# A change to a kernel

A Trainium2 kernel in raw Bass. Each change is traced through the code before it is run; then its result is given, and at the end why.

## The inputs

From the reference program:

~~~python
D_MODEL = 1024
BATCH = 1
SEQ = 512
DEPTH = 1
HG_HEADS = 4
HG_DK = 128
HG_DV = 128
HG_K = HG_HEADS * HG_DK
HG_V = HG_HEADS * HG_DV
HG_CHUNK = 64
NSA_HEADS = 8
NSA_KV = 2
NSA_DH = 64
NSA_HPG = NSA_HEADS // NSA_KV
NSA_Q = NSA_HEADS * NSA_DH
NSA_KVW = NSA_KV * NSA_DH
CMP_BLOCK = 32
CMP_STRIDE = 16
CMP_HID = 128
SEL_BLOCK = 64
SEL_TOPK = 8
WINDOW = 512
Q_BLOCK = 128
FORCE_BONUS = 1000.0
REL_BUCKETS = 32
REL_MAX_DIST = 1024
D_FF = 4 * D_MODEL
EPS = 1e-6
NEG_BIG = -1e30
_SPLITS = (HG_K, HG_K, HG_V, HG_V, NSA_Q, NSA_KVW, NSA_KVW, NSA_KVW, NSA_KVW, NSA_KVW, NSA_KVW, 3 * NSA_HEADS, D_MODEL, D_MODEL)
IN_COLS = sum(_SPLITS)
kernel_name = "hybrid_hgrn2_nsa_block"
_drawn_inputs = setup_inputs
def setup_inputs(seed: int = 0) -> dict:
    key = jax.random.key(seed)
    ks = jax.random.split(key, 17)
    f32 = jnp.float32
    def nrm(k, shape, scale):
        return jax.random.normal(k, shape, f32) * scale
    def gain(k, shape):
        return 1.0 + 0.02 * jax.random.normal(k, shape, f32)
    return {
        "x": nrm(ks[0], (BATCH, SEQ, D_MODEL), 1.0),
        "rel_bias": nrm(ks[1], (REL_BUCKETS, NSA_HEADS), 0.5),
        "hg_lb_logits": nrm(ks[2], (DEPTH, HG_K), 0.5),
        "norm_mix": gain(ks[3], (DEPTH, D_MODEL)),
        "w_in": nrm(ks[4], (DEPTH, D_MODEL, IN_COLS), D_MODEL ** -0.5),
        "hg_out_gain": gain(ks[5], (DEPTH, HG_DV)),
        "nsa_qk_gain": gain(ks[6], (DEPTH, 4, NSA_DH)),
        "cmp_pos": nrm(ks[7], (DEPTH, 2, CMP_BLOCK, NSA_DH), 0.02),
        "cmp_w1": nrm(ks[8], (DEPTH, 2, CMP_BLOCK * NSA_DH, CMP_HID), (CMP_BLOCK * NSA_DH) ** -0.5),
        "cmp_b1": nrm(ks[9], (DEPTH, 2, CMP_HID), 0.01),
        "cmp_w2": nrm(ks[10], (DEPTH, 2, CMP_HID, NSA_DH), CMP_HID ** -0.5),
        "w_branch_a": nrm(ks[11], (DEPTH, HG_V, D_MODEL), HG_V ** -0.5),
        "w_branch_b": nrm(ks[12], (DEPTH, NSA_Q, D_MODEL), NSA_Q ** -0.5),
        "w_out": nrm(ks[13], (DEPTH, D_MODEL, D_MODEL), D_MODEL ** -0.5),
        "norm_mlp": gain(ks[14], (DEPTH, D_MODEL)),
        "w_up": nrm(ks[15], (DEPTH, D_MODEL, D_FF), D_MODEL ** -0.5),
        "w_down": nrm(ks[16], (DEPTH, D_FF, D_MODEL), 0.5 * D_FF ** -0.5),
    }
def setup_inputs(seed=0):
    import zlib
    import numpy as np
    out = dict(_drawn_inputs(seed))
    spreads = {}
    factors = {'norm_mix': 3.583,
     'hg_out_gain': 7.643,
     'nsa_qk_gain': 8.0,
     'cmp_pos': 35.0,
     'cmp_b1': 57.837,
     'norm_mlp': 15.783,
     'rel_bias': 5.58}
    for name, (base, spread) in spreads.items():
        noise = np.random.default_rng([zlib.crc32(name.encode()), seed]).standard_normal(out[name].shape)
        drawn = base * np.exp(spread * noise) if base else spread * noise
        out[name] = jnp.asarray(drawn.astype(out[name].dtype))
    for name, factor in factors.items():
        out[name] = (out[name] * factor).astype(out[name].dtype)
    return out
~~~

## The kernel

This version passes the check below. Parts that the changes do not touch are left out, as marked.

~~~python
from contextlib import ExitStack
import numpy as np
import concourse.bass as bass
from concourse import mybir
F32 = mybir.dt.float32
F32R = mybir.dt.float32r
U8 = mybir.dt.uint8
ACT = mybir.ActivationFunctionType
ALU = mybir.AluOpType
AX_X = mybir.AxisListType.X
P = 128
D = 1024
S = 512
# ... lines 14 to 18 left out
NCMP = 31
# ... lines 20 to 50 left out
def build_block(nc, xT, w, oh, masks, ident_in, small_in, w2, rel, scratch, skewed, out):
    with ExitStack() as ctx:
        base = (nc.sbuf_base + 31) // 32 * 32
        def at(name, kb, shape, dt=F32):
            return nc.alloc_sbuf_tensor_at(name, shape, dt, offset=base + int(kb * 1024))
        def sem(name):
            return ctx.enter_context(nc.semaphore(name))
        ones = at("ones", 0, [P, P])
        pair_ones = at("pair_ones", 0.5, [P, P])
        ident = at("ident", 1, [P, P])
        mask = at("mask", 1.5, [P, 6 * 256], U8)
        mask_f = at("mask_f", 190.5, [P, 5 * 16 + 32])
        small = at("small", 3.75, [P, 128])
        g_mix, g_mlp = small[:, 0:8], small[:, 8:16]
        g_hg, g_q, g_kc, g_ks, g_kw, b1_k, b1_v = (small[:, n:n + 1] for n in range(16, 23))
        pos_k, pos_v = small[:, 23:39], small[:, 39:55]
        eps = small[:, 64:65]
        r_tok, minus_r_tok = small[:, 68:72], small[:, 72:76]
        hhi = at("hhi", 4.5, [P, KT, S], F32R)
        hlo = at("hlo", 20.5, [P, KT, S], F32R)
        wraw = at("wraw", 36.5, [P, NRAW, CW])
        wsp = at("wsp", 52.5, [P, 2, NSPLIT, CW], F32R)
        whi, wlo = wsp[:, 0], wsp[:, 1]
        x0 = at("x0", 68.5, [P, KT, S])
        xsq = at("xsq", 84.5, [P, KT, S])
        q_raw = at("q_raw", 68.5, [P, HG, S])
        q_dec = at("q_dec", 76.5, [P, HG, S])
        k_dec = at("k_dec", 84.5, [P, HG, S])
        f = at("f", 92.5, [P, HG, S])
        e = at("e", 100.5, [P, HG, S])
        tot = at("tot", 100.5, [P, HG * S])
        sc = at("sc", 108.5, [P, HG, 10, P])
        near = at("near", 156.5, [P, 16, 32])
        v_i = at("v_i", 128.5, [P, ST, S])
        gs = at("gs", 136.5, [P, HG, S])
        oahi = at("oahi", 144.5, [P, HG, S], F32R)
        oalo = at("oalo", 152.5, [P, HG, S], F32R)
        qn = at("qn", 160.5, [P, 4, S])
        ksn = at("ksn", 168.5, [P, S])
        kwn = at("kwn", 170.5, [P, S])
        v_sw = at("v_sw", 172.5, [P, ST, 256])
        kc_raw = at("kc_raw", 176.5, [P, S])
        vc_raw = at("vc_raw", 178.5, [P, S])
        sq = at("sq", 180.5, [P, 2, S])
        rstd = at("rstd", 184.5, [P, 2, S])
        tmp = at("tmp", 188.5, [P, S])
        oblo = at("oblo", 190.5, [P, 4, S], F32R)
        pt_low = [at("pt_low0", 186.5, [P, 2, 2, 256]), at("pt_low1", 198.5, [P, 2, 2, 256])]
        pt_high = [at("pt_high0", 116.5, [P, 2, 4, 256]), at("pt_high1", 178.5, [P, 2, 4, 256])]
        cst = at("cst", 204.5, [P, 336])
# ... lines 101 to 107 stand in the diff
        p_last = [at("p_last0", 202.5, [P, S]), at("p_last1", 1.5, [P, S])]
        obhi = at("obhi", 136.5, [P, 4, S], F32R)
        vc = at("vc", 176.5, [P, 2, DH])
        pc = at("pc", 177, [P, 256])
        pcT = [at("pcT0", 96.5, [P, S]), at("pcT1", 98.5, [P, S])]
        x2 = at("x2", 100.5, [P, KT, S])
        uhi = at("uhi", 116.5, [P, UP_T, S], F32R)
        ulo = at("ulo", 148.5, [P, UP_T, S], F32R)
        ghi = at("ghi", 68.5, [P, KT, S], F32R)
        glo = at("glo", 84.5, [P, KT, S], F32R)
        r_ring = at("r_ring", 4.5, [P, 2, S])
        u_ring = at("u_ring", 8.5, [P, 2, S])
        t_ring = at("t_ring", 12.5, [P, 2, S])
        gate3 = cst[:, 0:96].rearrange("p (t c) -> p t c", t=ST)
        sums = cst[:, 96:104].rearrange("p (r g) -> p r g", r=4)
        rinv = cst[:, 104:112].rearrange("p (r g) -> p r g", r=4)
        mins = small[:, 80:88].rearrange("p (r g) -> p r g", r=4)
        mc, sumc, okc = (cst[:, n:n + 8] for n in (112, 120, 128))
        wcs = [cst[:, 136:144], small[:, 96:104]]
        w2_k, w2_v = cst[:, 144:272], cst[:, 272:336]
        relx = at("relx", 198.5, [33, NH])
        ohs = at("ohs", 199.5, [33, TW])
        line = at("line", 202.5, [NH, TW - 128])
        line2 = at("line2", 198.75, [NH, 128])
        hid = at("hid", 202.5, [P, 8, 64])
        gel = [hid[:, 6, :], hid[:, 4, :]]
        fold = at("fold", 3, [P, 64])
        hraw = at("hraw", 178.5, [P, 256])
        kcn = at("kcn", 4.25, [P, 32])
        bank = [ctx.enter_context(nc.psum_tensor(f"bank{n}", [P, 512], F32)) for n in range(8)]
        w_landed = [sem(f"w_landed{n}") for n in range(NRAW)]
        w_split = sem("w_split")
        w_open = sem("w_open")
        w_hi = sem("w_hi")
        w_used = sem("w_used")
        x_in = [sem(f"x_in{n}") for n in range(4)]
        consts_in, small_landed = sem("consts_in"), sem("small_landed")
        bias_line = sem("bias_line")
        line_out = sem("line_out")
        skew_out = sem("skew_out")
        bias_in = sem("bias_in")
        x_again = sem("x_again")
        set_up = sem("set_up")
        lines_copied = sem("lines_copied")
        y_read = sem("y_read")
        gs_raw = sem("gs_raw")
        free = [sem("bank0_read"), sem("bank1_read")]
        stat_in = sem("stat_in")
        stat_out = sem("stat_out")
        rs_ready = sem("rs_ready")
        rs_used = sem("rs_used")
        act_step = sem("act_step")
        dve_step = sem("dve_step")
        x_hi, x_lo, h_hi = sem("x_hi"), sem("x_lo"), sem("h_hi")
        half_split = sem("half_split")
        tok_stat, tok_rs = sem("tok_stat"), sem("tok_rs")
        first_out, gs_out = sem("first_out"), sem("gs_out")
        blocks_in = sem("blocks_in")
        g_lo = sem("g_lo")
        f_exp, kq_ready = sem("f_exp"), sem("kq_ready")
# ... lines 168 to 174 stand in the diff
        o_free = sem("o_free")
        g_sig = sem("g_sig")
        gs_ready = sem("gs_ready")
# ... lines 178 to 184 stand in the diff
        cs_done, cs_shift, cp_ready, cp_scaled, cpT_done, cpT_copied = (
            sem(n) for n in ("cs_done", "cs_shift", "cp_ready", "cp_scaled", "cpT_done", "cpT_copied"))
        s_done = [sem("s_done0"), sem("s_done1")]
        s_shift = [sem("s_shift0"), sem("s_shift1")]
        p_scaled = [sem("p_scaled0"), sem("p_scaled1")]
        t_done = [sem("t_done0"), sem("t_done1")]
        pt_ready = [sem("pt_ready0"), sem("pt_ready1")]
        pv_done = [sem("pv_done0"), sem("pv_done1")]
        p_exp, w_ready, ob_hi, ob_lo = (sem(n) for n in ("p_exp", "w_ready", "ob_hi", "ob_lo"))
        gate_sig = sem("gate_sig")
        mix_f, mix_hi, mix_lo = sem("mix_f"), sem("mix_hi"), sem("mix_lo")
        x2_ready, x2_sq, sq_sum = sem("x2_ready"), sem("x2_sq"), sem("sq_sum")
        relu_d, u_t, u_f, u_hi, u_lo = (sem(n) for n in ("relu_d", "u_t", "u_f", "u_hi", "u_lo"))
        y_ready, y_out = sem("y_ready"), sem("y_out")
        users = ["f2", "q2", "f3", "q3"]
        users = users + ["kc", "vc", "ks", "kw", "st_ks", "nq0", "st_kw", "nq1", "st_q0", "nq2", "st_q1",
                 "nq3", "st_q2", "st_q3", "g0", "g1", "g2", "cmp_k", "g3", "st_kc", "ga0", "st_o0", "cmp_v"]
        for h in range(1, HG):
            users += [f"ga{h}", f"st_o{h}"]
        users += ["ga4", "ga5", "ga6", "ga7", "gb0", "gb1"]
        users += ["pad1"] * (len(users) % 2)
        for n in range(2, KT):
            users += [f"gb{n}", f"pad{n}"]
        N_PADS = sum(name.startswith("pad") for name in users)
        FIRST_PAD = next(name for name in users if name.startswith("pad"))
        users += [f"wo{n}" for n in range(KT)]
        USE = {name: n for n, name in enumerate(users)}
        U0 = len(users)
        def bank_of(name):
            return bank[USE[name] % 2]
        def score_bank(t, g):
            return bank[((2, 3), (1, 7))[t % 2][g]]
        def p_tile(t, g, n):
            return p_ring[:, t % 4, g, 0:n] if t % 4 < 3 else p_last[g][:, 0:n]
        block = ctx.enter_context(nc.Block())
        @block.sync
        def _(sp):
            def load(c, slot):
                sp.dma_start(wraw[:, slot, :], w[c]).then_inc(w_landed[slot], 16)
            load(0, 0)
            for n in range(4):
                sp.dma_start(x0[:, 2 * n:2 * n + 2, :], xT[:, 2 * n:2 * n + 2, :]).then_inc(x_in[n], 16)
# ... lines 227 to 235 left out
        def _(pool):
            def split(c, raw, two):
                pool.tensor_scalar(whi[:, two, :], wraw[:, raw, :], 1.0, 0.0, ALU.mult, ALU.add).then_inc(w_hi, 1)
                pool.wait_ge(w_hi, c + 1)
                pool.tensor_tensor(wlo[:, two, :], wraw[:, raw, :], whi[:, two, :].bitcast(F32),
                                   ALU.subtract).then_inc(w_split, 1)
# ... lines 242 to 248 left out
            for half in range(2):
                c = slice(512 * half, 512 * half + 512)
                pool.tensor_scalar(whi[:, 1, c], wraw[:, 1, c], 1.0, 0.0, ALU.mult, ALU.add).then_inc(
                    half_split, 1)
                pool.wait_ge(half_split, 2 * half + 1)
                pool.tensor_tensor(wlo[:, 1, c], wraw[:, 1, c], whi[:, 1, c].bitcast(F32), ALU.subtract).then_inc(
# ... lines 255 to 285 left out
        def _(pe):
# ... lines 287 to 339 left out
            pe.wait_ge(set_up, 3)
# ... lines 341 to 394 left out
            def near_level(n):
# ... lines 396 to 398 left out
                for h in range(HG):
                    for t in range(ST):
                        c = (4 * h + t) * 16
                        for j in range(4):
                            at_ = slice(t * P + 32 * j, t * P + 32 * j + 32)
                            right = q_dec[:, h, at_].rearrange("p (n two m) -> p n two m", two=2, m=m)
# ... lines 405 to 437 left out
                            c = (h % 2) * 256 + j * P
                            last = pe.matmul(to[:, c:c + P], k_dec[:, h, 2 * j * P:2 * j * P + P],
                                             q_dec[:, h, (2 * j + 1) * P:(2 * j + 2) * P], start=True, stop=True)
                    last.then_inc(sc_done, 1)
            def level_256():
                pe.wait_ge(decayed, 9)
                for h in range(HG):
                    to = sc_bank() if h < 2 else bank[h]
                    for j in range(2):
                        last = pe.matmul(to[:, 256 * j:256 * j + 256], k_dec[:, h, j * P:j * P + P],
                                         q_dec[:, h, 256:512], start=True, stop=True)
                    last.then_inc(sc_done, 1)
            project("kc")
            own(0)
            project("vc")
            own(1)
            project("ks")
            near_level(0)
            project("kw")
            stat("st_ks", pair_ones[:], sq[:, 0, :])
            near_level(1)
            project("nq0")
            stat("st_kw", pair_ones[:], sq[:, 1, :])
            near_level(2)
            project("nq1")
            stat("st_q0", pair_ones[:], sq[:, 0, :])
            near_level(3)
            project("nq2")
            stat("st_q1", pair_ones[:], sq[:, 1, :])
            near_level(4)
            project("nq3")
            stat("st_q2", pair_ones[:], sq[:, 0, :])
            level_32()
            pe.wait_ge(tok_copied, 4)
            parts = token_major(["m0", "m1", "m2"], NM, MCOLS)
            next(parts)
            stat("st_q3", pair_ones[:], sq[:, 1, :])
            level_64()
            next(parts)
            level_128()
            next(parts)
# ... lines 479 to 485 stand in the diff
                    n = 8 * half + i
                    last = pe.matmul(bank[4 + j][:, 0:256].rearrange("p (two h) -> p two h", two=2),
                                     xsp[j][:, n].rearrange("p two c -> p (two c)"),
                                     wsp[:, :, slot, i * P:i * P + P], start=n == 0, stop=n == 15)
                last.then_inc(w_used, 1)
            def fold_hidden(j):
                pe.wait_ge(set_up, 4)
                pe.wait_ge(hraw_ready, j + 1)
                for part in range(2):
                    last = pe.matmul(bank[4 + j][:, 256:320], hraw[:, part * P:part * P + P], fold[:],
                                     start=part == 0, stop=part == 1)
                last.then_inc(folded, 1)
            def mixed_values(h):
                to = bank[2 + h]
                for n, (s_t, t0, blk, nb) in enumerate(
                        [(0, 0, 0, 1), (0, 1, 4, 1), (0, 2, 6, 2), (1, 1, 1, 1), (1, 2, 8, 2), (2, 2, 2, 1),
                         (2, 3, 5, 1), (3, 3, 3, 1)]):
                    last = pe.matmul(to[:, t0 * P:(t0 + nb) * P], v_i[:, s_t, h * P:h * P + P],
                                     sc[:, h, blk:blk + nb, :].rearrange("p b t -> p (b t)"),
                                     start=n == 0, stop=n == 7, skip_group_check=True)
                last.then_inc(o_done, 1)
            project("g0")
            pe.wait_ge(tok_copied, 8)
            hidden(0, 0)
            level_256()
            project("g1")
            hidden(0, 1)
            for n in range(2):
                pe.wait_ge(sc_kept[n], 8)
            pe.wait_ge(near_placed, 1)
            mixed_values(0)
            fold_hidden(0)
            project("g2")
            hidden(1, 0)
            mixed_values(1)
            pe.wait_ge(gel_ready, 1)
            to = claim("cmp_k")
            pe.matmul(to[:, 0:64], w2_k, gel[0], start=True, stop=True).then_inc(cmp_out, 1)
            project("g3")
            hidden(1, 1)
            stat("st_kc", pair_ones[:], hid[:, 7, :], 64)
# ... lines 527 to 549 left out
            def c_scores(qb):
                if qb:
                    pe.wait_ge(cs_shift, qb)
                for i in range(4):
                    for g in range(2):
                        q_, rows = q_tile(4 * g + i, qb)
                        last = pe.matmul(bank[2 + g][:, 32 * i:32 * i + NCMP], q_, kcn[rows, 0:NCMP], start=True,
# ... lines 557 to 559 left out
            def c_turn(qb):
# ... lines 561 to 563 left out
                for g in range(2):
                    last = pe.transpose(bank[4][:, g * P:g * P + P], pc[:, g * P:g * P + P], ident[:])
# ... lines 566 to 586 left out
            def turn(t):
# ... lines 588 to 590 left out
                for g in range(2):
# ... lines 592 to 594 left out
                    for kb in range(qb + 1):
                        last = pe.transpose(bank[4 + g][:, kb * P:kb * P + P], p_tile(t, g, S)[:, kb * P:kb * P + P],
                                            ident[:])
# ... lines 598 to 661 left out
            for half in range(HALVES):
# ... lines 663 to 675 left out
                with pe.Fori(0, KT // 2) as i:
                    for j in range(2):
                        b = (r0 + j) % 2
                        pe.wait_ge(free[b], i + (r0 + j) // 2)
                        for part in range(2):
                            slot = (c0 + 2 * j + part) % NSPLIT
                            pe.wait_ge(w_split, 4 * i + (c0 + 2 * j + part + 1))
                            for k in range(8):
                                kk = 8 * part + k
# ... lines 685 to 691 left out
        def _(act):
            act.dma_start(small[:, 0:SMALL], small_in).then_inc(small_landed, 16)
            for dst, src in ((relx[0:32, :], rel), (ohs[:], oh),
                             (ident[:], ident_in), (cst[:, 144:336], w2), (mask_f[:], masks)):
# ... lines 696 to 698 left out
            def link(ins):
                steps[0] += 1
                ins.then_inc(act_step, 1)
                act.wait_ge(act_step, steps[0])
            rs = [0]
            outs = [0]
            def inverse_rms(name, dim, n=S):
# ... lines 706 to 708 left out
                source = bank_of(name) if name != "stat_x" else bank[5]
                if rs[0] >= 2:
                    act.wait_ge(rs_used, rs[0] - 1)
                link(act.activation(to, source[:, 0:n], ACT.Ln, scale=1.0 / dim, bias=eps))
                act.activation(to, to, ACT.Exp, scale=-0.5).then_inc(rs_ready, 1)
                rs[0] += 1
                return to
            act.wait_ge(small_landed, 16)
            for n in range(4):
                act.wait_ge(x_in[n], 16)
                for k in (2 * n, 2 * n + 1):
                    act.activation(hhi[:, k, :], x0[:, k, :], ACT.Copy, scale=g_mix[:, k:k + 1]).then_inc(x_hi, 1)
            for n in range(4):
                act.activation(xsq[:, 2 * n:2 * n + 2, :], x0[:, 2 * n:2 * n + 2, :], ACT.Square).then_inc(x2_sq, 1)
            act.wait_ge(set_up, 3)
            act.wait_ge(bias_line, 2)
            act.activation(line[:], bank[6][0:NH, 0:512], ACT.Copy, scale=-1.0).then_inc(lines_copied, 1)
            act.activation(line2[:], bank[7][0:NH, 0:P], ACT.Copy, scale=-1.0).then_inc(lines_copied, 1)
            act.wait_ge(lines_copied, 2)
            act.dma_start(scratch[:, 0:512], line[:]).then_inc(line_out, 16)
            act.dma_start(scratch[:, 512:TW], line2[:]).then_inc(line_out, 16)
            inverse_rms("stat_x", D)
            act.wait_ge(tok_stat, 1)
            link(act.activation(r_tok, bank[4][:, 0:2 * ST:2], ACT.Ln, scale=1.0 / D, bias=eps))
            act.activation(r_tok, r_tok, ACT.Exp, scale=-0.5).then_inc(tok_rs, 1)
            act.wait_ge(tok_rs, 1)
            act.activation(minus_r_tok, r_tok, ACT.Copy, scale=-1.0).then_inc(tok_rs, 1)
            act.wait_ge(tok_rs, 2)
            for h in range(HG):
                act.wait_ge(first_out, 2 * h + 1)
                act.activation(e[:, h, :], e[:, h, :], ACT.Exp, scale=-1.0).then_inc(f_exp, 1)
            act.wait_ge(line_out, 32)
            act.dma_start(skewed, bass.AP(tensor=scratch.tensor, offset=P - 1, ap=[[TW, NH], [-1, P], [1, S]])
                          ).then_inc(skew_out, 16)
            act.wait_ge(w_used, AT["i3"] + 1)
            for t in range(ST):
                act.activation(v_i[:, t, :], bank[2 + t][:], ACT.Copy, scale=r_tok[:, t:t + 1]).then_inc(tok_copied, 1)
            squares = [0]
            def square(raw):
                act.wait_ge(raw_copied, squares[0] + 1)
                if squares[0] >= 2:
# ... lines 750 to 779 stand in the diff
            inverse_rms("st_q1", DH)
            square(qn[:, 3, :])
            act.wait_ge(sc_kept[0], 4)
            act.wait_ge(sc_kept[1], 3)
            for j in range(4):
                rows, c = slice(32 * j, 32 * j + 32), slice(32 * j, 32 * j + 32)
                last = act.activation(sc[rows, :, 0:4, c], near[rows, :, :].rearrange("p (h t) c -> p h t c", h=HG),
                                      ACT.Copy)
            last.then_inc(near_placed, 1)
            inverse_rms("st_q2", DH)
            inverse_rms("st_q3", DH)
            for n in range(2):
                act.wait_ge(sc_done, SC_128 + n + 1)
                act.activation(sc[:, 2 * n:2 * n + 2, 4:6, :].rearrange("p h b t -> p h (b t)"),
                               bank[6 + n][:].rearrange("p (h t) -> p h t", h=2), ACT.Copy).then_inc(sc_kept[n], 1)
            act.wait_ge(w_used, AT["m2"] + 1)
            for t in range(ST):
                act.activation(v_sw[:, t, :], bank[2 + t][:, 0:256], ACT.Copy, scale=r_tok[:, t:t + 1])
                act.activation(gate3[:, t, :], bank[2 + t][:, 256:MCOLS], ACT.Exp, scale=minus_r_tok[:, t:t + 1]
                               ).then_inc(tok_copied, 1)
            def gelu_exp(j):
                act.wait_ge(csum, j + 1)
                act.activation(hid[:, 3 * j + 2, :], hid[:, 3 * j + 1, :], ACT.Exp,
                               scale=-2.0 * 0.7978845608028654).then_inc(cexp, 1)
            def copy_hidden(j):
                act.wait_ge(w_used, AT[f"c{j}1"] + 1)
                if j:
                    act.wait_ge(folded, j)
                act.activation(hraw[:], bank[4 + j][:, 0:256], ACT.Copy).then_inc(hraw_ready, 1)
            def copy_256(h):
                act.wait_ge(sc_done, SC_128 + 2 + h + 1)
                act.activation(sc[:, h, 6:10, :].rearrange("p b t -> p (b t)"), bank[6 + h if h < 2 else h][:],
                               ACT.Copy).then_inc(sc_kept[h % 2], 1)
            for h in range(HG):
                copy_256(h)
            copy_hidden(0)
            gelu_exp(0)
            act.wait_ge(cmp_out, 1)
            link(act.activation(hid[:, 0, :], bank_of("cmp_k")[:, 0:64], ACT.Copy))
            link(act.activation(hid[:, 7, :], bank_of("cmp_k")[:, 0:64], ACT.Square))
            act.sem_inc(free[USE["cmp_k"] % 2], 1)
            act.sem_inc(stat_in, 1)
# ... lines 822 to 834 left out
            for h in range(HG):
# ... lines 836 to 839 left out
                act.activation(oahi[:, h, :], o_ring[:, h % 2, :], ACT.Copy).then_inc(oa_hi, 1)
# ... lines 841 to 843 left out
            for qb in range(ST):
# ... lines 845 to 849 left out
                for g in range(2):
                    last = act.activation(pcT[g][:, qb * P:qb * P + P], bank[4][:, g * P:g * P + P], ACT.Copy)
                last.then_inc(cpT_copied, 1)
            def evacuate(t):
# ... lines 854 to 859 left out
                act.activation(to[:, 0, 0:qb + 1, c:c + P], bank[4][:, 0:(qb + 1) * P].rearrange("p (k q) -> p k q", q=P),
                               ACT.Copy).then_inc(pt_ready[0], 1)
            def out_high(i):
                for g in range(2):
                    act.wait_ge(pv_done[g], 4 * i + 4)
                act.activation(obhi[:, i, :], bank[6][:], ACT.Copy).then_inc(ob_hi, 1)
# ... lines 866 to 885 left out
            for n in range(KT):
                act.wait_ge(mix_f, n + 1)
                act.activation(hhi[:, n, :], rstd[:, n % 2, :], ACT.Copy).then_inc(mix_hi, 1)
            for n in range(KT):
                act.wait_ge(x2_ready, n + 1)
                act.activation(ghi[:, n, :], x2[:, n, :], ACT.Copy, scale=g_mlp[:, n:n + 1]).then_inc(h_hi, 1)
# ... lines 892 to 898 left out
            for half in range(HALVES):
                c0 = N_STRAIGHT + half * 2 * UP_T
                r0 = U0 + half * (UP_T + KT)
                t0 = half * UP_T
                with act.Fori(0, UP_T // 4) as i:
                    for j in range(4):
                        b, s = (r0 + j) % 2, j % 2
                        act.wait_ge(w_used, 4 * i + (c0 + j + 1))
                        act.activation(r_ring[:, s, :], bank[b][:], ACT.Relu).then_inc(relu_d, 1)
                        act.wait_ge(u_f, 4 * i + (t0 + j + 1))
                        act.activation(uhi[:, 4 * i + j, :], u_ring[:, s, :], ACT.Copy).then_inc(u_hi, 1)
            for n in range(KT):
                act.wait_ge(y_ready, n + 1)
                act.dma_start(out[n], x2[:, n, :]).then_inc(y_out, 16)
            act.wait_ge(y_out, 16 * KT)
        @block.vector
        def _(dve):
            steps = [0]
            def link(ins):
                steps[0] += 1
                ins.then_inc(dve_step, 1)
                dve.wait_ge(dve_step, steps[0])
            def leave(ins, name):
                ins.then_inc(free[USE[name] % 2], 1)
            dve.memset(ones[:], 1.0).then_inc(set_up, 1)
            link(dve.memset(pair_ones[:], 0.0))
            dve.memset(pair_ones[0:64, 0:64], 1.0)
            dve.memset(eps, EPS)
            dve.memset(pair_ones[64:128, 64:128], 1.0).then_inc(set_up, 1)
            dve.memset(relx[32:33, :], -BIG).then_inc(set_up, 1)
            link(dve.memset(sc[:, :, 0:4, :], 0.0))
            dve.wait_ge(small_landed, 16)
            for k in range(KT):
                dve.wait_ge(x_hi, k + 1)
                dve.scalar_tensor_tensor(hlo[:, k, :], x0[:, k, :], g_mix[:, k:k + 1], hhi[:, k, :].bitcast(F32),
                                         ALU.mult, ALU.subtract).then_inc(x_lo, 1)
            for n in range(1, 4):
                dve.wait_ge(x2_sq, n + 1)
                link(dve.tensor_tensor(xsq[:, 0:2, :], xsq[:, 0:2, :], xsq[:, 2 * n:2 * n + 2, :], ALU.add))
            dve.tensor_tensor(xsq[:, 0, :], xsq[:, 0, :], xsq[:, 1, :], ALU.add).then_inc(stat_in, 1)
            dve.wait_ge(consts_in, 16 * N_CONSTS)
            def first_output(n, to):
                dve.wait_ge(w_used, n + 1)
                dve.tensor_tensor(to, bank[n][:], rx[:], ALU.mult).then_inc(first_out, 1)
            def scaled(name, to):
# ... lines 944 to 950 stand in the diff
                            .broadcast_to([P, 5, 16, 16]))
            link(dve.tensor_copy(mask[:, 5 * 256:].rearrange("p (t c) -> p t c", t=8),
                                 mask_f[:, 5 * 16:].rearrange("p (one c) -> p one c", one=1)
                                 .broadcast_to([P, 8, 32])))
            def start_head(h):
                dve.wait_ge(f_exp, h + 1)
                link(dve.tensor_scalar(f[:, h, :], e[:, h, :], BIG, 1.0, ALU.min, ALU.add))
                link(dve.reciprocal(f[:, h, :], f[:, h, :]))
                link(dve.scalar_tensor_tensor(k_dec[:, h, :], e[:, h, :], BIG, f[:, h, :], ALU.min, ALU.mult))
                dve.wait_ge(first_out, 2 * h + 2)
                dve.tensor_tensor(q_dec[:, h, :], q_raw[:, h, :], f[:, h, :], ALU.mult).then_inc(kq_ready, 1)
            dve.wait_ge(rs_ready, 1)
            dve.sem_inc(rs_used, 1)
            for h in range(2):
                first_output(2 * h, e[:, h, :])
                first_output(2 * h + 1, q_raw[:, h, :])
            start_head(0)
            scaled("f2", e[:, 2, :])
            dve.sem_inc(first_out, 1)
            start_head(1)
            scaled("q2", q_raw[:, 2, :])
            dve.sem_inc(first_out, 1)
            scaled("f3", e[:, 3, :])
            dve.sem_inc(first_out, 1)
            start_head(2)
            scaled("q3", q_raw[:, 3, :])
            dve.sem_inc(first_out, 1)
            start_head(3)
            dve.wait_ge(kq_ready, HG)
            dve.sem_inc(decayed, 1)
            flat = near[:].rearrange("p x c -> p (x c)")
            def keep_own(pair):
                dve.wait_ge(sc_done, 4 * pair + 4)
                dve.copy_predicated(flat[:, 256 * pair:256 * pair + 256], mask[:, 5 * 256:],
                                    bank[6 + pair][:, 0:256]).then_inc(sc_kept[pair], 1)
            tot_at = {}
            o_ = 0
            for m in LEVELS[1:]:
                tot_at[m] = (o_, HG * S // m)
                o_ += HG * S // m
            def totals(m):
                if m == 1:
                    return f[:].rearrange("p h t -> p (h t)")
                return tot[:, tot_at[m][0]:tot_at[m][0] + tot_at[m][1]]
            def advance(n):
                m = LEVELS[n]
                nb = HG * S // (2 * m)
                t = totals(m).rearrange("p (n two) -> p n two", two=2)
                kv = k_dec[:].rearrange("p h t -> p (h t)").rearrange("p (n two m) -> p n two m", two=2, m=m)
                qv = q_dec[:].rearrange("p h t -> p (h t)").rearrange("p (n two m) -> p n two m", two=2, m=m)
                dve.tensor_tensor(totals(2 * m).rearrange("p (n one) -> p n one", one=1), t[:, :, 0:1], t[:, :, 1:2],
                                  ALU.mult)
                dve.tensor_tensor(kv[:, :, 0, :], kv[:, :, 0, :], t[:, :, 1:2].broadcast_to([P, nb, m]), ALU.mult)
                link(dve.tensor_tensor(qv[:, :, 1, :], qv[:, :, 1, :], t[:, :, 0:1].broadcast_to([P, nb, m]),
                                       ALU.mult))
                dve.sem_inc(decayed, 1)
            def keep_near(n):
                m = LEVELS[n]
                to = flat.rearrange("p (n two m) -> p n two m", two=2, m=m)
                dve.copy_predicated(to[:, :, 1, :], mask[:, n * 256:n * 256 + 256].rearrange("p (n m) -> p n m", m=m),
                                    bank[6 + n % 2][:, 0:256].rearrange("p (n m) -> p n m", m=m)
                                    ).then_inc(sc_kept[n % 2], 1)
            def keep_32():
                for j in (0, 2):
                    rows, c = slice(32 * j, 32 * j + 32), slice(32 * j + 32, 32 * j + 64)
                    last = dve.tensor_copy(sc[rows, :, 0:4, c],
                                           bank[7][rows, :].rearrange("p (h t c) -> p h t c", h=HG, t=4))
                last.then_inc(sc_kept[1], 1)
            def keep_64():
                for pair in range(2):
                    dve.tensor_copy(sc[0:64, 2 * pair:2 * pair + 2, 0:4, 64:P],
                                    bank[6 + pair][0:64, :].rearrange("p (h t c) -> p h t c", h=2, t=4)
                                    ).then_inc(sc_kept[pair], 1)
            normed_n = [0]
            def norm(raw, gain):
                n = normed_n[0]
                dve.wait_ge(rs_ready, n + 2)
                dve.wait_ge(raw_copied, n + 1)
                link(dve.scalar_tensor_tensor(raw, raw, gain, rstd[:, (n + 1) % 2, :], ALU.mult, ALU.mult))
                dve.sem_inc(rs_used, 1)
                dve.sem_inc(normed, 1)
# ... lines 1032 to 1063 stand in the diff
                advance(n)
                if n < 5:
                    keep_near(n)
                if n == 5:
                    keep_32()
                if n == 6:
                    keep_64()
                if n >= 1:
                    name, raw_, gain = (("st_ks", ksn[:], g_ks), ("st_kw", kwn[:], g_kw), ("st_q0", qn[:, 0, :], g_q),
                                       ("st_q1", qn[:, 1, :], g_q), ("st_q2", qn[:, 2, :], g_q),
                                       ("st_q3", qn[:, 3, :], g_q))[n - 1]
                    norm(raw_, gain)
                    leave_stat(name)
                if n < 5:
                    raw(("kw", "nq0", "nq1", "nq2", "nq3")[n], (kwn[:], *(qn[:, i, :] for i in range(4)))[n], raw_copied)
            dve.wait_ge(sc_done, SC_128 + 2)
            advance(7)
            dve.wait_ge(tok_copied, 8)
            link(dve.tensor_scalar(gate3, gate3, 1.0, None, ALU.add))
            link(dve.reciprocal(gate3, gate3))
            def gate_g(h):
                scaled(f"g{h}", gs[:, h, :])
                dve.sem_inc(gs_out, 1)
            def gelu(j):
                u_, t_, e_ = (hid[:, 3 * j + n, :] for n in range(3))
                dve.wait_ge(folded, j + 1)
                link(dve.tensor_scalar(u_, bank[4 + j][:, 256:320], (b1_k, b1_v)[j], None, ALU.add))
                link(dve.tensor_tensor(t_, u_, u_, ALU.mult))
                link(dve.tensor_scalar(t_, t_, 0.044715, 1.0, ALU.mult, ALU.add))
                link(dve.tensor_tensor(t_, t_, u_, ALU.mult))
                link(dve.tensor_scalar(t_, t_, -50.0, None, ALU.max))
                dve.sem_inc(csum, 1)
                dve.wait_ge(cexp, j + 1)
                link(dve.tensor_scalar(e_, e_, 1.0, None, ALU.add))
                link(dve.reciprocal(e_, e_))
                dve.tensor_tensor(gel[j], u_, e_, ALU.mult).then_inc(gel_ready, 1)
            gate_g(0)
            gate_g(1)
            gelu(0)
            gate_g(2)
            gate_g(3)
            dve.wait_ge(rs_ready, 8)
# ... lines 1106 to 1124 left out
            def oa_low(h):
                dve.wait_ge(oa_hi, h + 1)
                dve.tensor_tensor(oalo[:, h, :], o_ring[:, h % 2, :], oahi[:, h, :].bitcast(F32),
                                  ALU.subtract).then_inc(oa_lo, 1)
# ... lines 1129 to 1144 left out
            def by_head(v):
                return v.rearrange("p (h one) -> p h one", one=1)
            def c_shift(qb):
# ... lines 1148 to 1155 left out
                for g in range(2):
                    hs = slice(4 * g, 4 * g + 4)
                    last = dve.tensor_tensor(
                        pcv[:, hs, :], bank[2 + g][:, 0:P].rearrange("p (h c) -> p h c", h=4)[:, :, 0:nc_],
                        bias[:, hs, s0:s0 + 16 * (nc_ - 1) + 1:16], ALU.add)
                link(last)
                link(dve.tensor_reduce(mc, pcv, AX_X, ALU.min))
                link(dve.tensor_tensor(pcv, pcv, by_head(mc).broadcast_to([P, NH, nc_]), ALU.subtract))
                dve.sem_inc(cs_shift, 1)
                dve.tensor_scalar(okc, mc, BIG / 10, None, ALU.is_lt)
            def c_weight(qb):
# ... lines 1167 to 1170 left out
                link(dve.tensor_reduce(sumc, pcv, AX_X, ALU.add))
# ... lines 1172 to 1175 left out
                dve.tensor_tensor(pcv, pcv, by_head(wc).broadcast_to([P, NH, nc_]), ALU.mult).then_inc(cp_scaled, 1)
# ... lines 1177 to 1182 left out
            def shift(t, g):
# ... lines 1184 to 1188 left out
                dve.tensor_tensor_reduce(
                    out=p_tile(t, g, n), in0=score_bank(t, g)[:, 0:n], in1=bias[:, 4 * g + gi // 2, S - n:S],
                    scale=1.0, scalar=3.0e38, op0=ALU.add, op1=ALU.min, accum_out=mins[:, t % 4, g:g + 1]
# ... lines 1192 to 1204 left out
            def out_low(i):
                dve.wait_ge(ob_hi, i + 1)
                dve.tensor_tensor(oblo[:, i, :], bank[6][:], obhi[:, i, :].bitcast(F32),
                                  ALU.subtract).then_inc(ob_lo, 1)
# ... lines 1209 to 1225 left out
            def mix_low(n):
                dve.wait_ge(mix_hi, n + 1)
                dve.tensor_tensor(hlo[:, n, :], rstd[:, n % 2, :], hhi[:, n, :].bitcast(F32),
                                  ALU.subtract).then_inc(mix_lo, 1)
            for n in range(KT):
# ... lines 1231 to 1238 left out
                dve.tensor_tensor(rstd[:, n % 2, :], gates[:, 0, n, :], gates[:, 1, n, :], ALU.add).then_inc(mix_f, 1)
# ... lines 1240 to 1243 left out
            def g_low(n):
                dve.wait_ge(h_hi, n + 1)
                dve.scalar_tensor_tensor(glo[:, n, :], x2[:, n, :], g_mlp[:, n:n + 1], ghi[:, n, :].bitcast(F32),
                                         ALU.mult, ALU.subtract).then_inc(g_lo, 1)
            for n in range(KT):
                dve.wait_ge(w_used, AT[f"wo{n}"] + 1)
                link(dve.tensor_tensor(x2[:, n, :], x2[:, n, :], bank_of(f"wo{n}")[:], ALU.add))
# ... lines 1251 to 1256 left out
                else:
                    link(dve.tensor_tensor(tmp[:], tmp[:], sq[:, n % 2, :], ALU.add))
# ... lines 1259 to 1261 left out
            for half in range(HALVES):
# ... lines 1263 to 1265 left out
                with dve.Fori(0, UP_T // 4) as i:
                    for j in range(4):
# ... lines 1268 to 1274 left out
                        dve.tensor_tensor(ulo[:, 4 * i + j, :], u_ring[:, s, :], uhi[:, 4 * i + j, :].bitcast(F32),
                                          ALU.subtract).then_inc(u_lo, 1)
                c0 += UP_T
                r0 += UP_T
                with dve.Fori(0, KT // 2) as i:
                    for j in range(2):
                        b = (r0 + j) % 2
                        dve.wait_ge(w_used, 4 * i + (c0 + 2 * j + 2))
                        if half == 0:
                            dve.tensor_tensor(x2[:, 2 * i + j, :], x2[:, 2 * i + j, :], bank[b][:], ALU.add
                                              ).then_inc(free[b], 1)
                        else:
                            dve.tensor_tensor(x2[:, 2 * i + j, :], x2[:, 2 * i + j, :], bank[b][:], ALU.add
# ... lines 1288 to 1307 left out
def lay_out(inputs):
# ... lines 1309 to 1344 left out
    at = N_STRAIGHT
    for half in range(HALVES):
# ... lines 1347 to 1350 left out
        for n in range(KT):
            for part in range(2):
                r = (half * UP_T + 8 * part) * P
# ... lines 1354 to 1385 left out
~~~

## The check

Each version is built for the chip and then run in the instruction-level simulator with its race detector on. The run must end, and the outputs must be finite and agree with the reference within bounds. A version can fail by a data race, a semaphore race, a deadlock, NaN or inf, wrong values, a read of memory that it has not written, or a refusal by the build. The simulator fills memory that was never written with NaN and refuses most reads of bytes that still belong to an earlier tile.

## Change 1, to the kernel above

~~~diff
--- before.py
+++ after.py
@@ -101,7 +101,8 @@
         rx = at("rx", 205.8125, [P, S])
         gates = at("gates", 68.5, [P, 2, KT, S])
         bias = at("bias", 100.5, [P, NH, S])
-        xf = [at("xf_k", 190.5, [P, 16, 2, 32]), at("xf_v", 144.5, [P, 16, 2, 32])]
+        raw_hi = at("raw_hi", 190.5, [P, 2, S], F32R)
+        raw_lo = at("raw_lo", 144.5, [P, 2, S], F32R)
         xsp = [at("xsp_k", 194.5, [P, 16, 2, 64], F32R), at("xsp_v", 148.5, [P, 16, 2, 64], F32R)]
         o_ring = at("o_ring", 190.5, [P, 2, S])
         p_ring = at("p_ring", 124.5, [P, 3, 2, S])
@@ -168,7 +169,7 @@
         decayed = sem("decayed")
         sc_done = sem("sc_done")
         near_placed = sem("near_placed")
-        raw_placed, xf_clear = sem("raw_placed"), sem("xf_clear")
+        blocks_hi, blocks_lo = sem("blocks_hi"), sem("blocks_lo")
         sc_kept = [sem("sc_kept6"), sem("sc_kept7")]
         tok_copied = sem("tok_copied")
         o_done = sem("o_done")
@@ -178,7 +179,7 @@
         raw_copied = sem("raw_copied")
         normed = sem("normed")
         oa_f, oa_hi, oa_lo = sem("oa_f"), sem("oa_hi"), sem("oa_lo")
-        xc_f, xc_hi, xc_lo = sem("xc_f"), sem("xc_hi"), sem("xc_lo")
+        raw_high, raw_low = sem("raw_high"), sem("raw_low")
         cexp, csum = sem("cexp"), sem("csum")
         hraw_ready, folded = sem("hraw_ready"), sem("folded")
         gel_ready, cmp_out, kcn_ready, vc_ready = (sem(n) for n in ("gel_ready", "cmp_out", "kcn_ready", "vc_ready"))
@@ -479,7 +480,8 @@
             for _ in parts:
                 pass
             def hidden(j, half):
-                pe.wait_ge(xc_lo, j + 1)
+                pe.wait_ge(set_up, 5)
+                pe.wait_ge(blocks_lo, j + 1)
                 take(f"c{j}{half}")
                 slot = AT[f"c{j}{half}"] % NSPLIT
                 for i in range(8):
@@ -750,30 +752,31 @@
                     act.wait_ge(stat_out, squares[0])
                 act.activation(sq[:, squares[0] % 2, :], raw, ACT.Square).then_inc(stat_in, 1)
                 squares[0] += 1
-            def blocks(j):
-                raw = (kc_raw, vc_raw)[j]
-                act.wait_ge(xf_clear, 1)
+            def blocks(j, part, halves=(0, 1)):
+                source = (kc_raw, vc_raw)[j][:] if part == 0 else raw_lo[:, j, :].bitcast(F32)
+                for par in halves:
+                    for g in range(2):
+                        v = source[64 * g:64 * g + 64, :].rearrange("p (n b two) -> p b n two", b=8, two=2)
+                        for a in range(2):
+                            last = act.activation(
+                                xsp[j][64 * par:64 * par + 64, 8 * a:8 * a + 8, part, 32 * g:32 * g + NCMP],
+                                v[:, :, a:a + NCMP, par], ACT.Copy)
+                if halves[-1] == 1:
+                    last.then_inc((blocks_hi, blocks_lo)[part], 1)
+            for j in range(2):
                 act.wait_ge(blocks_in, j + 1)
-                for par in range(2):
-                    for g in range(2):
-                        v = raw[64 * g:64 * g + 64, :].rearrange("p (n b two) -> p b n two", b=8, two=2)
-                        for a in range(2):
-                            last = act.activation(xf[j][64 * par:64 * par + 64, 8 * a:8 * a + 8, g, 0:NCMP],
-                                                  v[:, :, a:a + NCMP, par], ACT.Copy)
-                last.then_inc(raw_placed, 1)
-            def block_high(j):
-                act.wait_ge(xc_f, j + 1)
-                act.activation(xsp[j][:, :, 0, :], xf[j][:].rearrange("p n g c -> p n (g c)"), ACT.Copy
-                               ).then_inc(xc_hi, 1)
-            blocks(0)
-            blocks(1)
-            block_high(0)
-            block_high(1)
+                act.activation(raw_hi[:, j, :], (kc_raw, vc_raw)[j][:], ACT.Copy).then_inc(raw_high, 1)
+                blocks(j, 0)
+            act.wait_ge(raw_low, 1)
+            blocks(0, 1)
             square(ksn[:])
             square(kwn[:])
             inverse_rms("st_ks", DH)
+            act.wait_ge(raw_low, 2)
+            blocks(1, 1, (0,))
             square(qn[:, 0, :])
             inverse_rms("st_kw", DH)
+            blocks(1, 1, (1,))
             square(qn[:, 1, :])
             inverse_rms("st_q0", DH)
             square(qn[:, 2, :])
@@ -944,7 +947,16 @@
                 dve.wait_ge(w_used, AT[name] + 1)
                 link(dve.tensor_tensor(to, bank_of(name)[:], rx[:], ALU.mult))
                 dve.sem_inc(free[USE[name] % 2], 1)
-            dve.tensor_tensor(fold[:], ident[:, 0:64], ident[:, 64:P], ALU.add).then_inc(set_up, 1)
+            link(dve.tensor_tensor(fold[:], ident[:, 0:64], ident[:, 64:P], ALU.add))
+            dve.tensor_scalar(fold[:], fold[:], ident[:, NCMP:NCMP + 1], ident[:, 64 + NCMP:65 + NCMP], ALU.add, ALU.add
+                              ).then_inc(set_up, 1)
+            for j in range(2):
+                pos_ = (pos_k, pos_v)[j].rearrange("p (n one) -> p n one", one=1)
+                dve.memset(xsp[j][:, :, :, 32 + NCMP:64].bitcast(F32), 0.0)
+                link(dve.tensor_copy(xsp[j][:, :, 0, NCMP:32], pos_))
+                last = dve.tensor_tensor(xsp[j][:, :, 1, NCMP:32], pos_, xsp[j][:, :, 0, NCMP:32].bitcast(F32),
+                                         ALU.subtract)
+            last.then_inc(set_up, 1)
             link(dve.tensor_scalar(g_q, g_q, -(DH ** -0.5), None, ALU.mult))
             dve.tensor_copy(mask[:, 0:5 * 256].rearrange("p (l t c) -> p l t c", l=5, t=16),
                             mask_f[:, 0:5 * 16].rearrange("p (l one c) -> p l one c", l=5, one=1)
@@ -1032,32 +1044,20 @@
                 normed_n[0] += 1
             def leave_stat(name):
                 dve.sem_inc(free[USE[name] % 2], 1)
-            def positions(j):
-                pos_ = (pos_k, pos_v)[j]
-                dve.wait_ge(raw_placed, j + 1)
-                for g in range(2):
-                    last = dve.tensor_tensor(xf[j][:, :, g, 0:NCMP], xf[j][:, :, g, 0:NCMP],
-                                             pos_.rearrange("p (n one) -> p n one", one=1).broadcast_to([P, 16, NCMP]),
-                                             ALU.add)
-                last.then_inc(xc_f, 1)
-            def blocks_low(j):
-                dve.wait_ge(xc_hi, j + 1)
-                dve.tensor_tensor(xsp[j][:, :, 1, :], xf[j][:].rearrange("p n g c -> p n (g c)"),
-                                  xsp[j][:, :, 0, :].bitcast(F32), ALU.subtract).then_inc(xc_lo, 1)
+            def low(j):
+                dve.wait_ge(raw_high, j + 1)
+                dve.tensor_tensor(raw_lo[:, j, :], (kc_raw, vc_raw)[j][:], raw_hi[:, j, :].bitcast(F32),
+                                  ALU.subtract).then_inc(raw_low, 1)
             def raw(name, to, done):
                 scaled(name, to)
                 dve.sem_inc(done, 1)
             link(dve.memset(near[:], 0.0))
-            dve.memset(xf[0][:], 0.0)
-            dve.memset(xf[1][:], 0.0).then_inc(xf_clear, 1)
             raw("kc", kc_raw[:], blocks_in)
             keep_own(0)
-            positions(0)
+            low(0)
             raw("vc", vc_raw[:], blocks_in)
             keep_own(1)
-            positions(1)
-            blocks_low(0)
-            blocks_low(1)
+            low(1)
             raw("ks", ksn[:], raw_copied)
             for n in range(7):
                 dve.wait_ge(sc_done, SC_LEVEL[n])
~~~

### Trace

1. The hunks, in order.
- Hunk 1: `xf` goes. `raw_hi` comes at 190.5 and `raw_lo` at 144.5, each `[P, 2, S]` F32R. `xsp` stays at 194.5 and 148.5.
- Hunk 2: `raw_placed`, `xf_clear` become `blocks_hi`, `blocks_lo`.
- Hunk 3: `xc_f/hi/lo` become `raw_high`, `raw_low`.
- Hunk 4: PE `hidden` waits `set_up` 5 and `blocks_lo` j+1.
- Hunk 5: ScalarE rounds raw to `raw_hi`, and copies windows of both parts into `xsp`.
- Hunk 6: VectorE changes `fold`, and early on writes columns 31 and 63 of `xsp[0]` and `xsp[1]`, raising `set_up` to 5.
- Hunk 7: `positions`, `blocks_low` and the `xf` memsets go; `low(j)` comes.

2. Space for hunk 1. `raw_hi` is 2·512·4 = 4096 B, so 190.5 to 194.5, exactly the old `xf_k`. `raw_lo` is 144.5 to 148.5, the old `xf_v`. `mask_f` is also at 190.5 (112·4 = 448 B). Its readers are the VectorE mask copies, closed with `link`. ScalarE writes `raw_hi` only after `act.wait_ge(blocks_in, j + 1)`, which VectorE raises after those copies. That order holds.

3. Do the new semaphores lock up? ScalarE waits `blocks_in` 1, increments `raw_high` to 1, copies the part-0 windows of j=0, waits `blocks_in` 2, increments `raw_high` to 2, copies again, then waits `raw_low` 1. VectorE does `raw("kc")`, `keep_own(0)`, `low(0)` (needs `raw_high` 1), `raw("vc")`, `keep_own(1)`, `low(1)` (needs 2), `raw("ks")`. VectorE never waits on ScalarE's part-1 windows here. `raw_low` 2 precedes `raw("ks")` in VectorE's program, while ScalarE asks for it after `inverse_rms("st_ks", DH)`. There is no cycle in the printed lines. Nothing printed still waits on a removed semaphore.

4. Do the windows cover `xsp`? For part 0, a=0, par=0, g=0: partitions 0..63, n 0..7, columns 0..30. g=1 gives columns 32..62. a=1 gives n 8..15, with source index `a:a + NCMP` = 1..31. par=1 fills partitions 64..127. The remaining columns are 31 and 63. Column 63 comes from the memset of `32 + NCMP:64` = 63:64, and column 31 from `pos_` in part 0 and its remainder in part 1. Every byte that PE reads has a writer, and PE waits `set_up` 5 and `blocks_lo`. For j=1 the split call increments `blocks_lo` only when `halves[-1] == 1`, on the second call; queue order on ScalarE is strict FIFO, though completion of the earlier copies rests on that same order.

5. Does `fold` bring the positions in? `ident[:, 31:32]` is one at partition 31 and `ident[:, 95:96]` at partition 95. Adding both to every column makes each output column c receive rows c, 64+c, 31 and 95 of the hidden matrix, rows 31 and 95 being the weights times the high part and the remainder of the position column. Over both accumulated halves of the stationary operand this gives the position term once. The two pointer scalars are both F32, so they share a dtype, as the Trainium skill's VectorE page requires. Arithmetic closes.

6. What else lives where hunk 6 writes? `xsp[0]` begins at 194.5 and takes 16·2·64·4 = 8192 B, up to 202.5. A row n is 512 B, a part 256 B. Early tenants of that range:
- `relx` at 198.5, byte 4096, 32 B if NH is 8: n=8, part 0, columns 0..7. Columns 31 and 63 miss it.
- `line2` at 198.75, byte 4352, 512 B: n=8 part 1 and n=9 part 0. Both column 31 and column 63 of each fall inside it, on partitions 0..7.
- `ohs` at 199.5, byte 5120. `line` is 512 wide as read from `bank[6][0:NH, 0:512]`, so TW = 640 and `ohs` takes 2560 B: n=10 to n=14 whole. Column 31 of n=10 part 0 is `ohs` element 31, column 63 is element 63, and so on, on partitions 0..32.

7. Is VectorE ordered after those tenants finish? Its waits before the new memset, all printed: `small_landed`, `x_hi` up to 8, `x2_sq` up to 4, `consts_in`, and its own `dve_step`. `consts_in` shows at most that the constants have landed, which includes the write of `ohs`, not its reading. `x2_sq` 4 comes from ScalarE's squares, which stand in front of
`act.wait_ge(bias_line, 2)`, `act.activation(line2[:], ...)` and `act.dma_start(scratch[:, 512:TW], line2[:])`.
So VectorE may run its memset while ScalarE still waits for `bias_line`. VectorE's first wait on something later is `dve.wait_ge(rs_ready, 1)`, placed after hunk 6.

8. Could the other side wait for VectorE instead? ScalarE waits `set_up` 3, reached at the `relx` memset. PE has `pe.wait_ge(set_up, 3)` before the bias lines, whose matmul is left out; 4 and 5 are asked for only in `fold_hidden` and `hidden`. Nothing printed orders the `line2` write with VectorE's writes to n=8 and n=9. The DMA that reads `line2` is likewise unordered with them.

9. Consequences follow both ways. If VectorE is first, a zero or a position lands in `ohs` before PE reads it, and ScalarE's `line2` later destroys the position elements of `xsp[0]` at n=8 part 1 and n=9 part 0 on partitions 0..7. If it is late, a position may land in `line2` before the DMA has read it. Before the change, `xsp[0]` was first written by ScalarE in `block_high`, after `act.wait_ge(line_out, 32)`, so this overlap was then closed.

10. The same question for `xsp[1]`, 148.5 to 156.5: `oahi` and `oalo` are written much later, `near` starts at 156.5, `v_i` and `gs` end at 144.5. No early tenant appears there.

11. Weighing. Semaphore counts, window coverage and the `fold` arithmetic hold. The early writes to columns 31 and 63 of `xsp[0]` hit live `ohs` and `line2` bytes with no semaphore between the engines, on every schedule. Wrong values would follow, but the race detector meets the unordered access first. The forecast is a data race.

Verdict before the run: it fails with a data race (chance of passing: 4 in 100).

### Result

The version failed with a data race.

~~~text
RaceCondition: Single-core race (core 0)
WRITE(xsp_k_93) without proper synchronization with prior op READ(ohs_113) which is PE instruction #65, but this WRITE is only synchronized with PE instructions through #0.
Prior Instruction I-671 :  PE Matmult wait:S[consts_in]>=80 out=[dt.float32@bank6_set:[[512, 8], [1, 512]]] in=[dt.float32@ohs_113_set:[[640, 33], [1, 512]], dt.float32@relx_112_set:[[8, 33], [1, 8]]] start_tensor_calc=True stop_tensor_calc=True tile_size=(64, 32) tile_position=(0, 0)  update:S[bias_line]++1
Current Instruction I-4794 : DVE Memset out=[dt.float32@xsp_k_93_set+63:[[2048, 128], [64, 32]]] mode=Const constant=0 
~~~

## Trying a fix

Steps 6 and 7 found it: the column-63 memset of `xsp_k` meets PE instruction #65 reading `ohs`, with VectorE synchronized only through PE #0. `line_out` 32 must precede the whole loop: it covers `bias_line` 2, both line copies and both DMA reads.

~~~diff
--- before.py
+++ after.py
@@ -951,4 +951,5 @@
             dve.tensor_scalar(fold[:], fold[:], ident[:, NCMP:NCMP + 1], ident[:, 64 + NCMP:65 + NCMP], ALU.add, ALU.add
                               ).then_inc(set_up, 1)
+            dve.wait_ge(line_out, 32)
             for j in range(2):
                 pos_ = (pos_k, pos_v)[j].rearrange("p (n one) -> p n one", one=1)
~~~

VectorE writes `xsp` only after both line DMAs, which ScalarE issues behind `bias_line` 2 and `lines_copied` 2, so PE's read of `ohs` is covered as well. The new risk is a deadlock: ScalarE needs `set_up` 3, `x_in` and `bias_line`, all likely free of later VectorE work. The two increments total exactly 32. The windows, counts and `fold` look sound, though a fault hidden so far remains possible. Chance of passing: 85 in 100.

The patched version passed the check.

The run confirms that the added wait ends the race without a deadlock; it was not run on a chip. It cures the fault. "must precede the whole loop" is too wide: `xsp[1]` has no early tenant, so only j=0 needs the wait. The forecast guessed at left-out lines with "likely". The wait also holds back later VectorE work that does not touch these bytes. The wait and the loop could together be moved to the place after the `near` memset and before `raw("kc", ...)`; the wait is still needed there.

## Why change 1 failed

The rule comes from the message: a write on one engine must be ordered, here by a semaphore path, after another engine's earlier read of its bytes. A landed constant is not yet a read one. Before the change, `xsp[0]` was first written in `block_high`, after ScalarE's own wait for `line_out` 32.

On a chip the engines are independent, by the Trainium skill's architecture page. Zeros or positions could corrupt the bias line, depending on timing (not run).

The trace in hindsight. Steps 6, 7 and 9 decided it.

Step 11 is false where it says that the writes hit live bytes "on every schedule" and that "Wrong values would follow". Only the missing order holds on every schedule; the values depend on timing, and if the matmuls, the `line2` copy and its DMA finish first, nothing is damaged.

In step 10 only `gs` ends at 144.5; `v_i` ends at 136.5, and the conclusion about `xsp[1]` stands.

Step 8 rested on a left-out matmul. The message settles it: I-671 reads `ohs` and `relx`, waits for `consts_in` and updates `bias_line`. The overlap with `line2`, which no message named, is closed in the patched version by the same wait. That version's pass also supports the `fold` arithmetic and the window coverage in the simulator.

To carry over. When a buffer's first write is moved earlier in a kernel with hand-placed offsets, list in bytes every earlier tenant of that range and check that the write is ordered after each tenant's last reads and writes, DMAs included; where those run on another engine or in a DMA, find the semaphore path. A wait showing that the tenant's data landed does not show that it was read.
